# A change to a kernel

A Trainium2 kernel in raw Bass. Each change is traced through the code before it is run; then its result is given, and at the end why.

## The inputs

From the reference program:

~~~python
D_MODEL = 1024
BATCH = 1
SEQ = 512
DEPTH = 2
HEAD_DIM = 64
A_Q_HEADS = 8
A_KV_HEADS = 2
A_RADIUS = 128
B_HEADS = 4
B_V_DIM = 2 * HEAD_DIM
C_PATTERNS = ((128, 1), (512, 4), (2048, 16))
C_HEADS = 8
D_HEADS = 8
D_Q_RANK = 384
D_KV_RANK = 256
D_NOPE = 64
D_ROPE = 32
D_V = 64
ROPE_THETA = 10000.0
N_BRANCH = 4
BRANCH_WIDTH = 512
D_FF = 2816
CONV_WIDTH = 3
Q_BLOCK = 128
EPS = 1e-6
NEG = -1e30
IN_SPLITS = (
    A_Q_HEADS * HEAD_DIM,
    A_KV_HEADS * HEAD_DIM,
    A_KV_HEADS * HEAD_DIM,
    2 * B_HEADS * HEAD_DIM,
    2 * B_HEADS * HEAD_DIM,
    B_HEADS * B_V_DIM,
    3 * len(C_PATTERNS) * C_HEADS * HEAD_DIM,
    D_Q_RANK,
    D_KV_RANK,
    D_ROPE,
    N_BRANCH * D_MODEL,
)
N_IN = sum(IN_SPLITS)
kernel_name = "hybrid_gated_parallel_attn_encoder"
_drawn_inputs = setup_inputs
def setup_inputs(seed: int = 0) -> dict:
    key = jax.random.key(seed)
    ks = iter(jax.random.split(key, 40))
    f32 = jnp.float32
    L = DEPTH
    def nrm(shape, scale):
        return jax.random.normal(next(ks), shape, f32) * scale
    def gain(shape):
        return 1.0 + nrm(shape, 0.05)
    x = jax.random.normal(next(ks), (BATCH, SEQ, D_MODEL), f32)
    positions = (jnp.arange(SEQ, dtype=jnp.int32)[None, :]
                 + jax.random.randint(next(ks), (BATCH, 1), 0, 4096, dtype=jnp.int32))
    return {
        "x": x,
        "positions": positions,
        "norm1_g": gain((L, D_MODEL)),
        "w_in": nrm((L, D_MODEL, N_IN), D_MODEL ** -0.5),
        "a_q_norm": gain((L, HEAD_DIM)),
        "a_k_norm": gain((L, HEAD_DIM)),
        "a_sink": nrm((L, A_Q_HEADS), 0.5),
        "b_q_norm": gain((L, HEAD_DIM)),
        "b_k_norm": gain((L, HEAD_DIM)),
        "b_lam_q1": nrm((L, B_HEADS, HEAD_DIM), 0.1),
        "b_lam_k1": nrm((L, B_HEADS, HEAD_DIM), 0.1),
        "b_lam_q2": nrm((L, B_HEADS, HEAD_DIM), 0.1),
        "b_lam_k2": nrm((L, B_HEADS, HEAD_DIM), 0.1),
        "b_subln_g": gain((L, B_V_DIM)),
        "c_q_norm": gain((L, HEAD_DIM)),
        "c_k_norm": gain((L, HEAD_DIM)),
        "d_cq_norm": gain((L, D_Q_RANK)),
        "d_ckv_norm": gain((L, D_KV_RANK)),
        "d_w_uq": nrm((L, D_Q_RANK, D_HEADS * (D_NOPE + D_ROPE)), D_Q_RANK ** -0.5),
        "d_w_ukv": nrm((L, D_KV_RANK, D_HEADS * (D_NOPE + D_V)), D_KV_RANK ** -0.5),
        "d_q_norm": gain((L, D_NOPE + D_ROPE)),
        "d_k_norm": gain((L, D_NOPE + D_ROPE)),
        "w_branch": nrm((L, N_BRANCH, BRANCH_WIDTH, D_MODEL), BRANCH_WIDTH ** -0.5),
        "w_o": nrm((L, D_MODEL, D_MODEL), D_MODEL ** -0.5),
        "norm2_g": gain((L, D_MODEL)),
        "ffn_w_up": nrm((L, D_MODEL, 2 * D_FF), D_MODEL ** -0.5),
        "ffn_conv_w": nrm((L, CONV_WIDTH, 2 * D_FF), CONV_WIDTH ** -0.5),
        "ffn_conv_b": nrm((L, 2 * D_FF), 0.01),
        "ffn_w_down": nrm((L, D_FF, D_MODEL), D_FF ** -0.5),
    }
def setup_inputs(seed=0):
    import zlib
    import numpy as np
    out = dict(_drawn_inputs(seed))
    spreads = {}
    factors = {'a_q_norm': 7.418,
     'a_k_norm': 6.591,
     'a_sink': 8.0,
     'c_q_norm': 6.926,
     'c_k_norm': 6.854,
     'd_cq_norm': 8.0,
     'd_ckv_norm': 8.0,
     'd_q_norm': 8.0,
     'd_k_norm': 8.0,
     'ffn_conv_b': 5.657}
    for name, (base, spread) in spreads.items():
        noise = np.random.default_rng([zlib.crc32(name.encode()), seed]).standard_normal(out[name].shape)
        drawn = base * np.exp(spread * noise) if base else spread * noise
        out[name] = jnp.asarray(drawn.astype(out[name].dtype))
    for name, factor in factors.items():
        out[name] = (out[name] * factor).astype(out[name].dtype)
    return out
~~~

## The kernel

This version passes the check below. Parts that the changes do not touch are left out, as marked.

~~~python
import math
from contextlib import ExitStack
import numpy as np
import concourse.bass as bass
from concourse import mybir
F32 = mybir.dt.float32
F32R = mybir.dt.float32r
I32 = mybir.dt.int32
ALU = mybir.AluOpType
ACT = mybir.ActivationFunctionType
AXX = mybir.AxisListType.X
P = 128
DM, SEQ, DEPTH = 1024, 512, 2
TT = SEQ // P
DC = DM // P
HD = 64
# ... lines 17 to 20 left out
RES = 4
QR, KVR, NOPE, ROPE, DV = 384, 256, 64, 32, 64
# ... lines 23 to 30 left out
ROW = dict(norm1=0, norm2=8, cq=16, ckv=19, subln=21, aq=22, ak=23, bq=24, bk=25, cqn=26, ckn=27, dq=28, dk=29)
# ... lines 32 to 36 left out
C_SLOPES = [[2.0 ** (-8.0 * (j * 8 + i + 1) / 24) for i in range(8)] for j in range(3)]
def shape_constants():
# ... lines 39 to 48 left out
    for c in range(4):
        for half in range(2):
            rows = slice(64 * half, 64 * half + 64)
# ... lines 52 to 63 left out
class Signal:
    def __init__(self, handle, before, each, unit=1):
        self.handle, self.before, self.each, self.unit, self.n = handle, before, each, unit, 0
    def at(self, layer, k):
        return self.handle, self.unit * (layer * self.each + self.before + k)
    def up(self, own=None):
        self.n += 1
        if own is not None:
            own.last, own.k = self, self.n
        return self.handle, self.unit
class Own:
    def __init__(self, last, k=0):
        self.last, self.k = last, k
    def done(self, layer):
# ... lines 78 to 87 stand in the diff
    with ctx:
        _build(nc, io, ctx)
def _build(nc, io, ctx):
# ... lines 91 to 93 left out
    def signal(name, before=0, unit=1):
        s = Signal(ctx.enter_context(nc.semaphore(name)), before, EACH.get(name, 0), unit)
        signals[name] = s
        return s
# ... lines 98 to 106 left out
    rows = sb("rows", [P, 3, P])
# ... lines 108 to 115 left out
    stat = sb("stat", [P, 16, 32])
# ... lines 117 to 120 left out
    stage = work[:, 0:2048].rearrange("p (t n) -> p t n", t=4)
    sq = work[:, 2048:3072].rearrange("p (s n) -> p s n", s=2)
# ... lines 123 to 127 left out
    AD = 4096
# ... lines 129 to 138 left out
    merged = work[:, AD + 11776:AD + 15872].rearrange("p (c n) -> p c n", c=8)
# ... lines 140 to 144 left out
    gates = work[:, AD + 6144:AD + 8192].rearrange("p (t n) -> p t n", t=4)
# ... lines 146 to 156 left out
    raw_landed = [signal("raw_landed0", unit=16), signal("raw_landed1", unit=16)]
    hi_split = signal("hi_split")
    tile_split = signal("tile_split", before=2)
    tile_used = signal("tile_used", before=1)
# ... lines 161 to 167 stand in the diff
    tp_act = signal("tp_act", before=2)
    tp_dve = signal("tp_dve", before=2)
    s_ready = signal("s_ready")
    s_biased = signal("s_biased", before=1)
    p_ready = signal("p_ready")
    o_ready = signal("o_ready")
# ... lines 174 to 180 left out
    merged_sum = signal("merged_sum")
    merged_hi = signal("merged_hi")
    merged_lo = signal("merged_lo")
    conv_mid = signal("conv_mid")
    e_ready = signal("e_ready")
    hidden_val = signal("hidden_val")
    hidden_hi = signal("hidden_hi")
# ... lines 188 to 194 stand in the diff
    small_in = sem("small_in")
    setup_in = sem("setup_in")
# ... lines 197 to 202 left out
    rows_clear = sem("rows_clear")
# ... lines 204 to 249 left out
        for cb in range(2):
# ... lines 251 to 258 left out
    def all_keys(u):
        return 0, TT, TT // 2
    def near_keys(u):
# ... lines 262 to 265 left out
    def parameter_rows(layer):
        at = bass.ds(layer, 1)
        for name, key in (("norm1_g", "norm1"), ("norm2_g", "norm2"), ("d_cq_norm", "cq"), ("d_ckv_norm", "ckv"),
                          ("b_subln_g", "subln")):
            src = io[name][at].rearrange("a (r c) -> (a r) c", c=P)
# ... lines 271 to 278 stand in the diff
        yield rows[0:88, 1, :], conv_w[0:88, :]
        yield rows[0:44, 2, :], conv_w[88:132, :]
        yield rows[44:88, 2, :], io["ffn_conv_b"][at].rearrange("a (r c) -> (a r) c", c=P)
# ... lines 282 to 285 left out
    def _(sp):
        for dst, src in ((work[:, 512:1024].bitcast(I32), io["positions"][0, :].partition_broadcast(P)),
                         (work[:, 256:260].bitcast(I32), io["positions"].rearrange("a (t p) -> p (a t)", p=P)),
                         (work[:, 260:264].bitcast(I32), io["positions"].rearrange("a (p r) -> p (a r)", r=RES)),
# ... lines 290 to 295 stand in the diff
        with layers(sp) as l:
            for k, (pieces, chunks, cols, _last) in enumerate(weight_tiles(l)):
                sp.wait_ge(*tile_split.at(l, k - 1))
                dst = raw[:, k % 2, 0:chunks * cols].rearrange("p (c n) -> p c n", c=chunks)
                for at, n, src in pieces:
                    sp.dma_start(dst[:, :, at:at + n], src).then_inc(*(raw_landed[k % 2]).up())
        sp.wait_ge(*pj_dve.at(DEPTH, 0))
        sp.dma_start(io["y"].rearrange("a (t p) n -> p (a t) n", p=P), x_sb).then_inc(out_done, 16)
# ... lines 304 to 331 left out
    def _(pe):
        mm = nc.tensor.matmul
        pe.wait_ge(small_in, 16 * 4)
        with layers(pe) as l:
            n_tile, n_group, n_unit, n_normed = [0], [0], [0], [0]
# ... lines 337 to 391 left out
            def norm_transposes():
# ... lines 393 to 395 left out
                for c in range(DC):
# ... lines 397 to 405 left out
                    dst = norm_bank(g0, c)
# ... lines 407 to 433 left out
            def attention(n, scores_of, values_of, keys=all_keys, started=0, tile_out=None):
                if not started:
                    transposed_out()
                    pe.wait_ge(*pj_act.at(l, taken[pj_act]))
                first, group = n_unit[0], {}
                for step in range(started, n + 3):
                    if step < n:
                        if step >= 2:
                            pe.wait_ge(*s_biased.at(l, first + step - 1))
                        score(step, scores_of)
                    if 2 <= step < n + 2:
                        u = step - 2
                        pe.wait_ge(*p_ready.at(l, first + u + 1))
                        group[u] = n_group[0]
                        lo, hi, _mid = keys(u)
                        transposes([probs[:, u % 2, P * k:P * k + P] for k in range(lo, hi)], at=lo)
                    if step >= 3:
                        u = step - 3
                        pe.wait_ge(*tp_act.at(l, group[u] + 1))
                        pe.wait_ge(*tp_dve.at(l, group[u] + 1))
                        if u >= 2:
                            pe.wait_ge(*o_out.at(l, first + u - 1))
                        elif started and u == 0:
                            pe.wait_ge(*pj_act.at(l, taken[pj_act]))
                            pe.wait_ge(*pj_dve.at(l, taken[pj_dve]))
                        for out, st, mv, start, stop in values_of(u, OB[u % 2], probsT[:, u % 2, :]):
                            last = mm(out, st, mv, start=start, stop=stop)
                        last.then_inc(*o_ready.up())
                    if tile_out and step >= 12 and (step - 12) % 8 == 0:
                        tile_out((step - 12) // 8)
                n_unit[0] += n
                holder[2] = holder[3] = (o_out, n_unit[0])
# ... lines 466 to 527 left out
            attention(32, lambda u, out: [(out[:], qD[0:DQK, u % 8, P * (u // 8):P * (u // 8) + P], kD[0:DQK, u % 8, :])],
                      dense_values(lambda u, k: vD[:, k, DV * (u % 8):DV * (u % 8) + DV], DV),
                      tile_out=lambda t: normed_transposes(out_tiles(t)))
# ... lines 531 to 537 left out
            attention(32, a_scores,
                      dense_values(lambda u, k: vA[:, k, HD * ((u % 8) // 4):HD * ((u % 8) // 4) + HD], HD, near_keys),
                      keys=near_keys, started=2, tile_out=lambda t: normed_transposes(out_tiles(t)))
# ... lines 541 to 551 left out
            for cb in range(2):
                block(4, tokens_out(H), pj_dve,
                      before=lambda i, b: pe.wait_ge(*merged_lo.at(l, 2 * i + 2)) if cb == 0 and b == 0 else None)
            chunks_out = norm_transposes()
            hidden = 0
            for group in UP_GROUPS:
                for b in range(group):
                    block(4, features_out(H), pj_dve, before=chunks_out if hidden == 0 and b == 0 else None)
                for cb in range(2):
                    block(group, tokens_out(G), pj_dve,
                          before=lambda i, b: pe.wait_ge(*hidden_lo.at(l, hidden + 2 * i + 2)) if cb == 0 and b == 0 else None)
                hidden += 2 * group
    @block_.scalar
# ... lines 565 to 571 stand in the diff
            a(bias_b[:, t, :], work[:, 1024:1536], ACT.Abs, bias=stat[:, 0, t:t + 1]).then_inc(setup_act, 1)
        for r in range(RES):
            a(work[:, 2048 + P * r:2048 + P * r + P], work[:, 1024:1536].rearrange("p (i r) -> p r i", r=RES)[:, r, :], ACT.Abs,
# ... lines 575 to 578 left out
        a(trig[:, 1, :, :].rearrange("p t n -> p (t n)"), trig_abs, ACT.Sin).then_inc(setup_act, 1)
        act.wait_ge(x_in, 16)
# ... lines 581 to 587 stand in the diff
                act.wait_ge(*pj_ready.at(l, n_ready[0]))
                return PJ[(n_ready[0] - 1) % 4]
            def group():
                n_group[0] += 1
                act.wait_ge(*tp_ready.at(l, n_group[0]))
                return TP[(n_group[0] - 1) % 2]
            L = bass.ds(l, 1)
            def direct(dst, src):
                act.dma_start(dst, src, allow_slow_non_contiguous=True).then_inc(*direct_in.up())
            keep = x_keep.rearrange("(t p) n -> p t n", p=P)
            def staged_squares(width, extra=None, view=lambda s: s, before=None):
                for t in range(4):
                    if before is not None:
# ... lines 601 to 623 stand in the diff
                act.wait_ge(*own.done(l))
                a(dst, src[:, :].rearrange("p (c n) -> p c n", c=4), ACT.Copy, **kw).then_inc(*tp_act.up(own))
            def squares(added):
                for half in range(2):
                    for t in range(4):
                        act.wait_ge(*pj_dve.at(l, added + 4 * half + t + 1))
# ... lines 630 to 648 left out
            def attention(n, started=0, tile_out=None, keys=all_keys, **kw):
                first = n_unit[0]
                for step in range(started, n + 3):
                    if 2 <= step < n + 2:
                        u = step - 2
                        lo, _hi, mid = keys(u)
                        src = group()
                        if u >= 2:
                            act.wait_ge(*o_ready.at(l, first + u - 1))
                        a(probsT[:, u % 2, P * lo:P * mid], src[:, P * lo:P * mid], ACT.Copy).then_inc(*tp_act.up(own))
                    if step < n:
                        exps(step, keys=keys, **kw)
                    if tile_out and step >= 12 and (step - 12) % 8 == 0:
                        tile_out((step - 12) // 8)
                n_unit[0] += n
            def gates_out():
# ... lines 665 to 668 left out
                for m in range(4):
                    src = ready()
                    act.wait_ge(*own.done(l))
                    a(gates[:, m, :], src[:, :], ACT.Tanh, scale=0.5).then_inc(*pj_act.up(own))
            def branch_skipped():
                n_ready[0] += 4
                n_dve[0] += 4
            def gates_and_branch(order, start=lambda: None):
                for cb in range(2):
# ... lines 678 to 683 stand in the diff
                return gTh[:, 0:4, P * t:P * t + P]
            squares(-8)
            src = group()
            act.wait_ge(*own.done(l))
            a(prm[:, 0:NROW], src[:, 0:NROW], ACT.Copy).then_inc(*act_step.up(own))
            act.wait_ge(*own.done(l))
            a(prm[:, NROW:NROW + 88], src[:, P:P + 88], ACT.Copy).then_inc(*tp_act.up(own))
            norm_out(ROW["norm1"])
            act.dma_start(keep, x_sb).then_inc(*x_moved.up())
            for n, name in enumerate(("d_q_norm", "d_k_norm")):
                direct(rope_rows[:, n, :], io[name][L, NOPE:DQK].broadcast_to([P, ROPE]))
            direct(sink[:], io["a_sink"][L, :].broadcast_to([P, 8]))
# ... lines 696 to 703 stand in the diff
                    act.wait_ge(*x_moved.at(l, 1))
                    act.wait_ge(*gains_in.at(l, 1))
                if j == 1:
                    act.wait_ge(*o_out.at(l, 32))
                    act.dma_start(c0_keep.rearrange("(t p) n -> p t n", p=P), oN).then_inc(*c0_moved.up())
                    for n in range(2):
                        act.dma_start(c0_stats[n].rearrange("(t p) h -> p t h", p=P),
                                      stat[:, 12 + n, :].rearrange("p (t h) -> p t h", t=4)).then_inc(*c0_moved.up())
# ... lines 712 to 718 left out
                if j == 1:
                    act.wait_ge(*c0_moved.at(l, 3))
                    act.dma_start(oC[:, 0, :, :], c0_keep.rearrange("(p r) n -> p r n", r=RES)).then_inc(*c0_moved.up())
                    for n in range(2):
                        act.dma_start(stat[:, 5 + 3 * n, :].rearrange("p (r h) -> p r h", r=RES),
                                      c0_stats[n].rearrange("(p r) h -> p r h", r=RES)).then_inc(*c0_moved.up())
                for t in range(4):
                    half_out(lambda c0, c1: kT[:, c0:c1, P * t:P * t + P], same=prm[:, ROW["ckn"]:ROW["ckn"] + 1])
# ... lines 727 to 733 stand in the diff
                attention(8 if j else 32, started=2, **kw)
            act.wait_ge(*c_diff.at(l, 1))
            act.wait_ge(*own.done(l))
            a(stat[:, 12:15, :], stat[:, 12:15, :], ACT.Exp).then_inc(*c_exp.up(own))
            staged_squares(512, extra=lambda t, src: (vA[:, t, :], src[:, P:2 * P]),
                           before=lambda r: hi_out(gTh[:, 0:4, :].rearrange("p c (i r) -> p r c i", r=RES)[:, r]))
# ... lines 740 to 760 left out
            for hb in range(2):
                staged_squares(512, extra=lambda t, src: (
                    vD[:, t, 256 * hb:256 * hb + 256].rearrange("p (h n) -> p h n", h=4),
                    src[:, :].rearrange("p (h n) -> p h n", h=4)[:, :, NOPE:P]),
                    view=lambda s: s.rearrange("p (h n) -> p h n", h=4)[:, :, 0:NOPE])
# ... lines 766 to 782 left out
            staged_squares(512)
            for t in range(4):
# ... lines 785 to 791 stand in the diff
            act.wait_ge(*o_ready.at(l, n_unit[0]))
            act.wait_ge(*x_moved.at(l, 1))
            act.dma_start(x_sb, keep).then_inc(*x_moved.up())
# ... lines 795 to 829 left out
    def _(dve):
# ... lines 831 to 861 left out
        su(v.tensor_tensor(bias_a, bias_a, bias_b, ALU.add))
        su(v.tensor_tensor(bias_c0, bias_c0, bias_b, ALU.add))
        dist = work[:, 2048:2560].rearrange("p (r n) -> p r n", r=4)
        for n in range(2):
            su(v.tensor_tensor(bias_c12[:, n, :].rearrange("p (r n) -> p r n", r=4), dist,
# ... lines 867 to 873 stand in the diff
                dve.wait_ge(*pj_ready.at(l, n_ready[0]))
                return PJ[(n_ready[0] - 1) % 4]
            def group():
                n_group[0] += 1
                dve.wait_ge(*tp_ready.at(l, n_group[0]))
                return TP[(n_group[0] - 1) % 2]
            def rsqrt(n, means):
# ... lines 881 to 888 left out
                for _i in range(3):
# ... lines 890 to 894 left out
                    v.scalar_tensor_tensor(y, t, 1.5, y, ALU.add, ALU.mult).then_inc(*dve_step.up(own))
            def sums(outs, before=None):
# ... lines 897 to 906 stand in the diff
            def over(col, n):
                return col.unsqueeze(2).to_broadcast([P, col.shape[1], n])
            def head_norm():
# ... lines 910 to 926 stand in the diff
                dve.wait_ge(*tp_act.at(l, n_group[0]))
                dve.wait_ge(*own.done(l))
                v.scalar_tensor_tensor(lo, src[:, :].rearrange("p (c n) -> p c n", c=4), gain_col, hi.bitcast(F32), ALU.mult, ALU.subtract).then_inc(*tp_dve.up(own))
            def normalise():
                dve.wait_ge(*ssum.at(l, n_hi[0] + 8))
# ... lines 932 to 939 left out
            def norm_out(row):
                g0 = n_group[0]
                for c in range(DC):
                    group()
                    src = norm_bank(g0, c)
                    dve.wait_ge(*tp_act.at(l, n_group[0]))
                    v.scalar_tensor_tensor(hTl[:, c, :], src[:, :], prm[:, row + c:row + c + 1], hTh[:, c, :].bitcast(F32), ALU.mult, ALU.subtract).then_inc(*tp_dve.up(own))
            def bias_step(u, biased):
                dve.wait_ge(*s_ready.at(l, n_unit[0] + u + 1))
# ... lines 949 to 955 stand in the diff
                        bias_step(step, biased)
                    if 2 <= step < n + 2:
                        u = step - 2
                        _lo, hi, mid = keys(u)
                        src = group()
                        if u >= 2:
                            dve.wait_ge(*o_ready.at(l, first + u - 1))
                        dve.wait_ge(*tp_act.at(l, n_group[0]))
                        v.tensor_copy(probsT[:, u % 2, P * mid:P * hi], src[:, P * mid:P * hi]).then_inc(*tp_dve.up(own))
                    if step >= 3:
# ... lines 966 to 971 stand in the diff
            def biased_dense(bias_t, slopes, floor=None, head=lambda u: u % 8, keys=all_keys, mins=5):
                def biased(u, src, dst):
                    lo, hi, _mid = keys(u)
# ... lines 975 to 977 left out
                    v.tensor_tensor_reduce(out=dst[:, cols], in0=src[:, cols], in1=bias_t[:, u // 8, cols], scale=slopes[head(u)], scalar=start, accum_out=stat[:, mins, u:u + 1], op0=ALU.add, op1=ALU.min).then_inc(*s_biased.up(own))
# ... lines 979 to 982 left out
            def dense_out(with_sink=False):
                def out(u, src):
                    keep_outputs(u, src)
                    if u % 8 < 7:
                        return
                    t = u // 8
                    den = stat[:, 8, 8 * t:8 * t + 8]
                    if with_sink:
                        dve.wait_ge(*own.done(l))
                        v.tensor_tensor(den, den, stat[:, 11, 8 * t:8 * t + 8], ALU.add).then_inc(*dve_step.up(own))
                    dve.wait_ge(*own.done(l))
                    v.reciprocal(stat[:, 4, 16:24], den).then_inc(*dve_step.up(own))
                    o = heads(otok[:, t % 2, :], 8)
                    dve.wait_ge(*own.done(l))
                    v.tensor_tensor(o, o, over(stat[:, 4, 16:24], HD), ALU.mult).then_inc(*normed.up(own))
                return out
            def tile_steps(t, gain_col=1.0):
                lo_out(gTl[:, 0:4, P * t:P * t + P], gTh[:, 0:4, P * t:P * t + P], gain_col)
# ... lines 1001 to 1017 stand in the diff
                    if cb == 1:
                        start()
# ... lines 1020 to 1031 stand in the diff
            dve.wait_ge(*tp_act.at(l, 1))
            dve.wait_ge(*own.done(l))
            v.tensor_copy(prm[:, NROW + 88:NROW + 176], src[:, 256:344]).then_inc(*tp_dve.up(own))
            dve.wait_ge(*tp_act.at(l, 1))
            for at, n, key in ((0, 4, "aq"), (4, 4, "bq"), (8, 12, "cqn")):
                dve.wait_ge(*own.done(l))
                v.tensor_scalar(gain[:, at:at + n], consts[:, 128 + at:128 + at + n], prm[:, ROW[key]:ROW[key] + 1], None, ALU.mult).then_inc(*dve_step.up(own))
# ... lines 1039 to 1041 left out
            for j in range(3):
# ... lines 1043 to 1047 left out
                if j == 0:
# ... lines 1049 to 1053 left out
                    for n in range(2):
# ... lines 1055 to 1057 left out
                        v.tensor_reduce(lam[:, 4 * n:4 * n + 4], heads(lam_in[:, 2 * n, :], 4), AXX, ALU.add).then_inc(*(lam_dot if n else dve_step).up(own))
                head_norm()
                if j == 0:
                    dve.wait_ge(*lam_exp.at(l, 1))
                    dve.wait_ge(*own.done(l))
                    v.scalar_tensor_tensor(lam[:, 0:4], lam[:, 4:8], lamc[:, 0:1], lam[:, 0:4], ALU.subtract, ALU.subtract).then_inc(*dve_step.up(own))
# ... lines 1064 to 1070 stand in the diff
                    biased = biased_dense(bias_c0, C_SLOPES[0], keys=near_keys, mins=12)
                else:
                    def biased(h, src, dst):
                        for r in range(RES):
                            dve.sem_inc(waits_met, 1)
                            v.tensor_tensor_reduce(out=dst[:, P * r:P * r + P], in0=src[:, P * r:P * r + P], in1=bias_c12[:, j - 1, P * r:P * r + P], scale=C_SLOPES[j][h], scalar=MASKED, accum_out=stat[:, 5 + j, 8 * r + h:8 * r + h + 1], op0=ALU.add, op1=ALU.min).then_inc(*(s_biased if r == 3 else dve_step).up(own))
# ... lines 1077 to 1114 left out
            for t in range(4):
                for dup in range(2):
                    dve.wait_ge(*own.done(l))
                    v.tensor_tensor(kdup[:, t, :].rearrange("p (g d n) -> p g d n", g=2, d=2)[:, :, dup, :], heads(stage[:, t, 0:P], 2), over(stat[:, 2, 2 * t:2 * t + 2], HD), ALU.mult).then_inc(*dve_step.up(own))
                dve.wait_ge(*own.done(l))
                v.tensor_scalar(stage[:, t, 256:512], stage[:, t, 256:512], stat[:, 2, 8 + t:9 + t], None, ALU.mult).then_inc(*normed.up(own))
            for t in range(4):
                src = group()
                dve.wait_ge(*tp_act.at(l, n_group[0]))
                for c in range(2):
# ... lines 1125 to 1131 stand in the diff
                tt(tmp1, x1, sin, ALU.mult).then_inc(*dve_step.up(own))
                dve.wait_ge(*own.done(l))
# ... lines 1134 to 1144 left out
            for t in range(4):
# ... lines 1146 to 1148 left out
                v.tensor_scalar(stage[:, t, 0:QR], stage[:, t, 0:QR], stat[:, 2, t:t + 1], None, ALU.mult).then_inc(*normed.up(own))
            rt = [rope_tmp[:, 64 * n:64 * n + 64].rearrange("p (t n) -> p t n", t=4) for n in range(2)]
            rope(krr[:, :, 0:16], krr[:, :, 16:32], krr[:, :, 0:16], krr[:, :, 16:32], trig[:, 1, :, :], trig[:, 0, :, :], *rt)
            for t in range(4):
                src = group()
                dve.wait_ge(*tp_act.at(l, n_group[0]))
                for c in range(3):
# ... lines 1156 to 1169 stand in the diff
                v.tensor_tensor(rot, rot, rope_rows[:, 0:1, :].unsqueeze(1).to_broadcast([P, 4, 4, ROPE]), ALU.mult).then_inc(*dve_step.up(own))
                cs = [trig[:, n, :, :].unsqueeze(2).to_broadcast([P, 4, 4, 16]) for n in (1, 0)]
# ... lines 1172 to 1178 stand in the diff
                    half_out(lambda c0, c1: qD[0:DQK, 4 * hb + c0:4 * hb + c1, P * t:P * t + P], same=gain[0:DQK, 21:22], m=DQK)
# ... lines 1180 to 1197 stand in the diff
                    half_out(lambda c0, c1: kD[0:DQK, 4 * hb + c0:4 * hb + c1, P * t:P * t + P],
                             same=prm[0:DQK, ROW["dk"]:ROW["dk"] + 1], m=DQK)
            def biased_d(u, src, dst):
                v.tensor_scalar(dst, src[:, :], 1.0, MASKED, ALU.mult, ALU.min, accum_out=stat[:, 5, u:u + 1]).then_inc(*s_biased.up(own))
            attention(32, biased_d, dense_out(), tile_out=tile_steps)
            tile_steps(3)
            head_norm()
# ... lines 1205 to 1214 stand in the diff
                half_out(lambda c0, c1: qT[:, c0:c1, P * t:P * t + P], lambda c: gain[:, 4 + c:5 + c])
            head_norm()
# ... lines 1217 to 1223 stand in the diff
                t, h, m = u // 8, (u % 8) // 2, u % 2
                o = oB[:, t, P * h:P * h + P]
# ... lines 1226 to 1230 left out
                else:
                    dve.wait_ge(*own.done(l))
# ... lines 1233 to 1239 stand in the diff
                dve.wait_ge(*own.done(l))
                v.tensor_reduce(stat[:, 0, 4 * t:4 * t + 4], heads(sq[:, t % 2, :], 4), AXX, ALU.add).then_inc(*dve_step.up(own))
            rsqrt(16, [(0, 16, P)])
            for t in range(4):
                o = heads(oB[:, t, :], 4)
                dve.wait_ge(*own.done(l))
                v.tensor_tensor(o, o, over(stat[:, 2, 4 * t:4 * t + 4], P), ALU.mult).then_inc(*normed.up(own))
# ... lines 1247 to 1295 left out
def kernel(**inputs):
# ... lines 1297 to 1301 left out
    arrays, io = {}, {}
    given = {name: _np.ascontiguousarray(inputs[name]) for name in _INS}
    given.update(shape_constants())
    for name, a in given.items():
        arrays[f"in_{name}"] = a
        io[name] = nc.dram_tensor(f"in_{name}", a.shape, _mybir.dt.from_np(a.dtype), kind="ExternalInput").ap()
    io["y"] = nc.dram_tensor("out_y", (1, SEQ, DM), _mybir.dt.from_np(_np.dtype("float32")), kind="ExternalOutput").ap()
    build(nc, io)
    return _run(nc, [arrays], core_ids=[0]).results[0]["out_y"]
~~~

## The check

Each version is built for the chip and then run in the instruction-level simulator with its race detector on. The run must end, and the outputs must be finite and agree with the reference within bounds. A version can fail by a data race, a semaphore race, a deadlock, NaN or inf, wrong values, a read of memory that it has not written, or a refusal by the build. The simulator fills memory that was never written with NaN and refuses most reads of bytes that still belong to an earlier tile.

## Change 1, to the kernel above

~~~diff
--- before.py
+++ after.py
@@ -78,10 +78,10 @@
         return self.last.at(layer, self.k)
 EACH = dict(
     raw_landed0=119, raw_landed1=119, hi_split=186, tile_split=186, tile_used=132, pj_ready=216, pj_act=108,
-    pj_dve=108, sq_ready=60, sq_used=60, normed=78, tp_ready=237, tp_act=237, tp_dve=237, s_ready=144,
+    pj_dve=108, sq_used=60, normed=78, tp_ready=237, tp_act=237, tp_dve=237, s_ready=144,
     s_biased=144, p_ready=144, o_ready=144, o_out=144, gains_in=1, ssum=16, lam_dot=1, lam_exp=1, c_diff=1,
     c_exp=1, merged_sum=24, merged_hi=8, merged_lo=8, conv_mid=44, e_ready=22, hidden_val=22, hidden_hi=22,
-    hidden_lo=22, act_step=129, dve_step=531, params_in=22, direct_in=8, x_moved=2, c0_moved=6,
+    hidden_lo=22, act_step=189, dve_step=525, params_in=16, direct_in=8, x_moved=2, c0_moved=6,
 )
 def build(nc, io):
     ctx = ExitStack()
@@ -161,7 +161,6 @@
     pj_ready = signal("pj_ready", before=1)
     pj_act = signal("pj_act")
     pj_dve = signal("pj_dve", before=8)
-    sq_ready = signal("sq_ready")
     sq_used = signal("sq_used")
     normed = signal("normed")
     tp_ready = signal("tp_ready")
@@ -188,7 +187,7 @@
     hidden_lo = signal("hidden_lo")
     act_step = signal("act_step", before=1)
     dve_step = signal("dve_step", before=1)
-    params_in = signal("params_in", before=22, unit=16)
+    params_in = signal("params_in", before=16, unit=16)
     direct_in = signal("direct_in", unit=16)
     x_moved = signal("x_moved", unit=16)
     c0_moved = signal("c0_moved", unit=16)
@@ -271,8 +270,8 @@
             yield rows[ROW[key]:ROW[key] + src.shape[0], 0, :], src
         for name, key in (("a_q_norm", "aq"), ("a_k_norm", "ak"), ("b_q_norm", "bq"), ("b_k_norm", "bk"),
                           ("c_q_norm", "cqn"), ("c_k_norm", "ckn")):
-            for half in range(2):
-                yield rows[ROW[key]:ROW[key] + 1, 0, HD * half:HD * half + HD], io[name][at, :]
+            yield (rows[ROW[key]:ROW[key] + 1, 0, :].rearrange("p (a n) -> p a n", a=2),
+                   io[name][at, :].unsqueeze(1).to_broadcast([1, 2, HD]))
         yield rows[ROW["dq"]:ROW["dq"] + 1, 0, 0:NOPE], io["d_q_norm"][at, 0:NOPE]
         yield rows[ROW["dk"]:ROW["dk"] + 1, 0, 0:NOPE], io["d_k_norm"][at, 0:NOPE]
         conv_w = io["ffn_conv_w"][at].rearrange("a k (r c) -> (a k r) c", c=P)
@@ -290,6 +289,9 @@
                          (consts[:], io["k_consts"])):
             sp.dma_start(dst, src, allow_slow_non_contiguous=True).then_inc(small_in, 16)
         sp.dma_start(x_sb, io["x"].rearrange("a (t p) n -> p (a t) n", p=P)).then_inc(x_in, 16)
+        sp.wait_ge(rows_clear, 1)
+        for dst, src in list(parameter_rows(0))[6:]:
+            sp.dma_start(dst, src, allow_slow_non_contiguous=True).then_inc(params_in.handle, params_in.unit)
         for dst, src in ((bias_a, io["k_mask_a"]), (bias_c0, io["k_mask_c0"]),
                          (work[:, 0:256].rearrange("p (m n) -> p m n", m=2), io["k_mask_c12"])):
             sp.dma_start(dst, src).then_inc(setup_in, 16)
@@ -565,7 +567,7 @@
     def _(act):
         a = nc.scalar.activation
         act.wait_ge(rows_clear, 1)
-        for dst, src in parameter_rows(0):
+        for dst, src in list(parameter_rows(0))[:6]:
             act.dma_start(dst, src, allow_slow_non_contiguous=True).then_inc(params_in.handle, params_in.unit)
         act.wait_ge(setup_dve, 4)
         for t in range(4):
@@ -581,7 +583,7 @@
         act.wait_ge(rows_clear, 1)
         act.wait_ge(setup_act, 11)
         with layers(act) as l:
-            n_ready, n_group, n_unit, n_dve, n_merged = [0], [0], [0], [0], [0]
+            n_ready, n_group, n_unit, n_dve, n_merged, n_sq = [0], [0], [0], [0], [0], [0]
             own = Own(act_step)
             def ready():
                 n_ready[0] += 1
@@ -601,23 +603,19 @@
                         before(t)
                     src = ready()
                     if extra is not None:
-                        act.wait_ge(*own.done(l))
                         a(*extra(t, src), ACT.Copy).then_inc(*act_step.up(own))
-                    act.wait_ge(*own.done(l))
+                    if n_sq[0] >= 2:
+                        act.wait_ge(*sq_used.at(l, n_sq[0] - 1))
+                    a(view(sq[:, n_sq[0] % 2, 0:width]), view(src[:, 0:width]), ACT.Square).then_inc(*act_step.up(own))
+                    n_sq[0] += 1
                     a(stage[:, t, 0:width], src[:, 0:width], ACT.Copy).then_inc(*pj_act.up(own))
-                    if sq_ready.n >= 2:
-                        act.wait_ge(*sq_used.at(l, sq_ready.n - 1))
-                    act.wait_ge(*own.done(l))
-                    a(view(sq[:, sq_ready.n % 2, 0:width]), view(stage[:, t, 0:width]), ACT.Square).then_inc(*sq_ready.up(own))
             def half_out(dst, gain_of=None, same=None, m=P):
                 src = group()
                 if same is not None:
-                    act.wait_ge(*own.done(l))
                     a(dst(0, 2), src[0:m, 0:2 * P].rearrange("p (c n) -> p c n", c=2), ACT.Copy, scale=same).then_inc(*tp_act.up(own))
                 else:
                     for c in range(2):
-                        act.wait_ge(*own.done(l))
-                        a(dst(c, c + 1), src[0:m, P * c:P * c + P].unsqueeze(1), ACT.Copy, scale=gain_of(c)).then_inc(*(tp_act if c else act_step).up(own))
+                            a(dst(c, c + 1), src[0:m, P * c:P * c + P].unsqueeze(1), ACT.Copy, scale=gain_of(c)).then_inc(*(tp_act if c else act_step).up(own))
             def hi_out(dst, gain_col=None):
                 kw = {} if gain_col is None else dict(scale=gain_col)
                 src = group()
@@ -678,6 +676,9 @@
                     gates_out()
                     if cb == 1:
                         start()
+                    elif order == 1:
+                        for dst, src in parameter_rows((DEPTH - 1) - l):
+                            act.dma_start(dst, src, allow_slow_non_contiguous=True).then_inc(*params_in.up())
                     branch_skipped()
                     n_merged[0] += 4
             def oT(t):
@@ -696,8 +697,6 @@
             direct(lamc[:], io["k_lam"][L, :].broadcast_to([P, 2]))
             for n, name in enumerate(("b_lam_q1", "b_lam_k1", "b_lam_q2", "b_lam_k2")):
                 direct(lam_in[:, n, :], io[name][L].rearrange("a h n -> a (h n)").broadcast_to([P, 256]))
-            for dst, src in parameter_rows((DEPTH - 1) - l):
-                act.dma_start(dst, src, allow_slow_non_contiguous=True).then_inc(*params_in.up())
             for j in range(3):
                 staged_squares(512)
                 if j == 0:
@@ -727,7 +726,6 @@
                 kw = dict(subs=4, mins=5 + j, sums=8 + j) if j else dict(mins=12, sums=13, keys=near_keys)
                 for t in range(4):
                     src = ready()
-                    act.wait_ge(*own.done(l))
                     a(vB[:, t, :], src[:, :], ACT.Copy).then_inc(*pj_act.up(own))
                     if t < 2:
                         exps(t, **kw)
@@ -785,7 +783,6 @@
                 half_out(lambda c0, c1: kT[:, c0:c1, P * t:P * t + P], same=prm[:, ROW["bk"]:ROW["bk"] + 1])
             for t in range(4):
                 src = ready()
-                act.wait_ge(*own.done(l))
                 a(vB[:, t, :], src[:, :], ACT.Copy).then_inc(*pj_act.up(own))
             gates_and_branch(2, lambda: [exps(u) for u in range(2)])
             attention(32, started=2)
@@ -867,7 +864,7 @@
                                work[:, P * n:P * n + P].unsqueeze(1).to_broadcast([P, RES, P]), ALU.add))
         dve.wait_ge(x_in, 16)
         with layers(dve) as l:
-            n_ready, n_group, n_unit, n_hi = [0], [0], [0], [0]
+            n_ready, n_group, n_unit, n_hi, n_act = [0], [0], [0], [0], [0]
             own = Own(pj_dve)
             def ready():
                 n_ready[0] += 1
@@ -897,10 +894,10 @@
                 for t in range(4):
                     if before is not None:
                         before(t)
-                    dve.wait_ge(*sq_ready.at(l, sq_used.n + 1))
+                    n_act[0] += 1
+                    dve.wait_ge(*pj_act.at(l, n_act[0]))
                     parts = outs(t, sq[:, sq_used.n % 2, :])
                     for k, (dst, src) in enumerate(parts):
-                        dve.wait_ge(*own.done(l))
                         v.tensor_reduce(dst, src, AXX, ALU.add).then_inc(*(sq_used if k == len(parts) - 1 else dve_step).up(own))
             def heads(ap, h, w=None):
                 return ap.rearrange("p (h n) -> p h n", h=h)
@@ -910,17 +907,16 @@
                 sums(lambda t, s: [(stat[:, 0, 8 * t:8 * t + 8], heads(s, 8))])
                 rsqrt(32, [(0, 32, HD)])
                 for t in range(4):
-                    dve.wait_ge(*own.done(l))
+                    if t == 0:
+                        dve.wait_ge(*own.done(l))
                     v.tensor_tensor(heads(stage[:, t, :], 8), heads(stage[:, t, :], 8), over(stat[:, 2, 8 * t:8 * t + 8], HD), ALU.mult).then_inc(*normed.up(own))
             def half_out(dst, gain_of=None, same=None, m=P):
                 src = group()
                 dve.wait_ge(*tp_act.at(l, n_group[0]))
                 if same is not None:
-                    dve.wait_ge(*own.done(l))
                     v.tensor_scalar(dst(2, 4), src[0:m, 2 * P:4 * P].rearrange("p (c n) -> p c n", c=2), same, None, ALU.mult).then_inc(*tp_dve.up(own))
                 else:
                     for c in (2, 3):
-                        dve.wait_ge(*own.done(l))
                         v.tensor_scalar(dst(c, c + 1), src[0:m, P * c:P * c + P].unsqueeze(1), gain_of(c), None, ALU.mult).then_inc(*(tp_dve if c == 3 else dve_step).up(own))
             def lo_out(lo, hi, gain_col=1.0):
                 src = group()
@@ -949,7 +945,7 @@
                 if u >= 2:
                     dve.wait_ge(*p_ready.at(l, n_unit[0] + u - 1))
                 biased(u, SB[u % 2], scores[:, u % 2, :])
-            def attention(n, biased, out, started=0, keys=all_keys, tile_out=None):
+            def attention(n, biased, out, started=0, keys=all_keys, tile_out=None, merges=()):
                 first = n_unit[0]
                 for step in range(started, n + 3):
                     if step < n:
@@ -966,6 +962,8 @@
                         u = step - 3
                         dve.wait_ge(*o_ready.at(l, first + u + 1))
                         out(u, OB[u % 2][:, 0:256])
+                        if u < len(merges):
+                            merge(*merges[u])
                     if tile_out and step >= 12 and (step - 12) % 8 == 0:
                         tile_out((step - 12) // 8)
                 n_unit[0] += n
@@ -1001,17 +999,18 @@
             def gates_skipped():
                 n_ready[0] += 4
                 n_act[0] += 4
-            def branch_out(order, cb):
+            def branch_out(order, cb, later=()):
                 dve.wait_ge(*pj_act.at(l, n_act[0]))
                 for m in range(4):
                     src = ready()
-                    c = 4 * cb + m
-                    dst = merged[:, c, :] if order == 0 else gates[:, m, :]
-                    dve.wait_ge(*own.done(l))
+                    dst = merged[:, 4 * cb + m, :] if order == 0 else gates[:, m, :]
                     v.scalar_tensor_tensor(dst, gates[:, m, :], 1.0, src[:, :], ALU.add, ALU.mult).then_inc(*pj_dve.up(own))
-                    if order:
-                        dve.wait_ge(*own.done(l))
-                        v.tensor_tensor(merged[:, c, :], merged[:, c, :], dst, ALU.add).then_inc(*merged_sum.up(own))
+                    if order and m not in later:
+                        merge(cb, m)
+            def merge(cb, m):
+                c = 4 * cb + m
+                dve.wait_ge(*own.done(l))
+                v.tensor_tensor(merged[:, c, :], merged[:, c, :], gates[:, m, :], ALU.add).then_inc(*merged_sum.up(own))
             def gates_and_branch(order, start=lambda: None):
                 for cb in range(2):
                     gates_skipped()
@@ -1020,12 +1019,11 @@
                     if cb == 1 and order == 3:
                         for c in range(4):
                             merged_split(c)
-                    branch_out(order, cb)
+                    branch_out(order, cb, later=(2, 3) if cb == 1 and order < 3 else ())
             def merged_split(c):
                 dve.wait_ge(*merged_hi.at(l, c + 1))
                 dve.wait_ge(*own.done(l))
                 v.scalar_tensor_tensor(hTl[:, c, :], merged[:, c, :], 0.5, hTh[:, c, :].bitcast(F32), ALU.mult, ALU.subtract).then_inc(*merged_lo.up(own))
-            n_act = [0]
             normalise()
             dve.wait_ge(*params_in.at(l, 0))
             src = group()
@@ -1064,7 +1062,7 @@
                 for t in range(4):
                     half_out(lambda c0, c1: kT[:, c0:c1, P * t:P * t + P], same=prm[:, ROW["ckn"]:ROW["ckn"] + 1])
                 n_ready[0] += 12
-                n_act[0] += 12
+                n_act[0] += 4
                 if j == 0:
                     def keep(u, src):
                         v.tensor_copy(oN[:, u // 8, HD * (u % 8):HD * (u % 8) + HD], src[:, 0:HD]).then_inc(*o_out.up(own))
@@ -1125,7 +1123,6 @@
                     dve.wait_ge(*own.done(l))
                     v.scalar_tensor_tensor(gTl[:, LAT_KV + c, P * t:P * t + P], src[:, 256 + P * c:384 + P * c], prm[:, ROW["ckv"] + c:ROW["ckv"] + c + 1], gTh[:, LAT_KV + c, P * t:P * t + P].bitcast(F32), ALU.mult, ALU.subtract).then_inc(*(tp_dve if c else dve_step).up(own))
             n_ready[0] += 4
-            n_act[0] += 4
             def rope(out1, out2, x1, x2, cos, sin, tmp1, tmp2, last=dve_step):
                 tt = v.tensor_tensor
                 dve.wait_ge(*own.done(l))
@@ -1156,14 +1153,14 @@
                     dve.wait_ge(*own.done(l))
                     v.scalar_tensor_tensor(gTl[:, LAT_Q + c, P * t:P * t + P], src[:, P * c:P * c + P], prm[:, ROW["cq"] + c:ROW["cq"] + c + 1], gTh[:, LAT_Q + c, P * t:P * t + P].bitcast(F32), ALU.mult, ALU.subtract).then_inc(*(tp_dve if c == 2 else dve_step).up(own))
             n_ready[0] += 4
-            n_act[0] += 4
             gates_skipped()
             for hb in range(2):
                 sums(lambda t, s: [(stat[:, 0, 4 * t:4 * t + 4], heads(s[:, 0:384], 4))])
                 rsqrt(16, [(0, 16, DQK)])
                 for t in range(4):
                     q = heads(stage[:, t, 0:384], 4)
-                    dve.wait_ge(*own.done(l))
+                    if t == 0:
+                        dve.wait_ge(*own.done(l))
                     v.tensor_tensor(q, q, over(stat[:, 2, 4 * t:4 * t + 4], DQK), ALU.mult).then_inc(*dve_step.up(own))
                 rot = stage[:, :, 0:384].rearrange("p t (h n) -> p t h n", h=4)[:, :, :, NOPE:DQK]
                 dve.wait_ge(*own.done(l))
@@ -1172,7 +1169,6 @@
                 tmp = [rope_tmp[:, 256 * n:256 * n + 256].rearrange("p (t h n) -> p t h n", t=4, h=4) for n in range(2)]
                 rope(rot[:, :, :, 0:16], rot[:, :, :, 16:32], rot[:, :, :, 0:16], rot[:, :, :, 16:32], *cs, *tmp, last=normed)
                 n_ready[0] += 4
-                n_act[0] += 4
                 if hb == 0:
                     branch_out(0, 0)
                 for t in range(4):
@@ -1180,18 +1176,17 @@
             gates_skipped()
             for hb in range(2):
                 sums(lambda t, s: [(stat[:, 0, 4 * t:4 * t + 4], heads(s, 4)[:, :, 0:NOPE])])
-                for t in range(4):
-                    dve.wait_ge(*own.done(l))
-                    v.tensor_scalar(stat[:, 0, 4 * t:4 * t + 4], stat[:, 0, 4 * t:4 * t + 4], stat[:, 4, 8 + t:9 + t], None, ALU.add).then_inc(*dve_step.up(own))
+                total = stat[:, 0, 0:16].rearrange("p (t h) -> p t h", t=4)
+                dve.wait_ge(*own.done(l))
+                v.tensor_tensor(total, total, over(stat[:, 4, 8:12], 4), ALU.add).then_inc(*dve_step.up(own))
                 rsqrt(16, [(0, 16, DQK)])
                 for t in range(4):
                     k = heads(stage[:, t, :], 4)
-                    dve.wait_ge(*own.done(l))
+                    if t == 0:
+                        dve.wait_ge(*own.done(l))
                     v.tensor_tensor(k[:, :, 0:NOPE], k[:, :, 0:NOPE], over(stat[:, 2, 4 * t:4 * t + 4], NOPE), ALU.mult).then_inc(*dve_step.up(own))
-                    dve.wait_ge(*own.done(l))
                     v.tensor_tensor(k[:, :, NOPE:DQK], krr[:, t:t + 1, :].to_broadcast([P, 4, ROPE]), over(stat[:, 2, 4 * t:4 * t + 4], ROPE), ALU.mult).then_inc(*normed.up(own))
                 n_ready[0] += 4
-                n_act[0] += 4
                 if hb == 0:
                     branch_out(0, 1)
                 for t in range(4):
@@ -1205,10 +1200,10 @@
             for t in range(4):
                 half_out(lambda c0, c1: qT[:, c0:c1, P * t:P * t + P], lambda c: gain[:, c:c + 1])
             n_ready[0] += 4
-            n_act[0] += 4
             biased = biased_dense(bias_a, A_SLOPES, floor=lambda u: sink[:, u % 8:u % 8 + 1], keys=near_keys)
             gates_and_branch(1, lambda: [bias_step(u, biased) for u in range(2)])
-            attention(32, biased, dense_out(with_sink=True), started=2, keys=near_keys, tile_out=tile_steps)
+            attention(32, biased, dense_out(with_sink=True), started=2, keys=near_keys, tile_out=tile_steps,
+                      merges=((1, 2), (1, 3)))
             tile_steps(3)
             head_norm()
             for t in range(4):
@@ -1217,7 +1212,7 @@
             for t in range(4):
                 half_out(lambda c0, c1: kT[:, c0:c1, P * t:P * t + P], same=prm[:, ROW["bk"]:ROW["bk"] + 1])
             n_ready[0] += 12
-            n_act[0] += 12
+            n_act[0] += 4
             biased = biased_dense(bias_b, B_SLOPES, head=lambda u: (u % 8) // 2)
             gates_and_branch(2, lambda: [bias_step(u, biased) for u in range(2)])
             def out_b(u, src):
@@ -1233,7 +1228,7 @@
                     v.tensor_tensor(stat[:, 4, 0:1], stat[:, 4, 0:1], lam[:, h:h + 1], ALU.mult).then_inc(*dve_step.up(own))
                     dve.wait_ge(*own.done(l))
                     v.scalar_tensor_tensor(o, src[:, 0:P], stat[:, 4, 0:1], o, ALU.mult, ALU.add).then_inc(*o_out.up(own))
-            attention(32, biased, out_b, started=2)
+            attention(32, biased, out_b, started=2, merges=((1, 2), (1, 3)))
             for t in range(4):
                 dve.wait_ge(*own.done(l))
                 v.tensor_tensor(sq[:, t % 2, :], oB[:, t, :], oB[:, t, :], ALU.mult).then_inc(*dve_step.up(own))
~~~

### Trace

1. Hunks, in order.
- EACH: `sq_ready` dropped, `act_step` 129→189, `dve_step` 531→525, `params_in` 22→16, with its `before` 22→16.
- `parameter_rows`: two half-row DMAs per head gain become one broadcast DMA.
- SP issues items 6 onward of `parameter_rows(0)` after `rows_clear`; ACT issues the first six.
- ACT `staged_squares`: Square now reads PSUM, and the stage Copy comes last, on `pj_act`. `half_out` and `vB` copies lose `own.done`.
- ACT reloads `rows` inside `gates_and_branch(1)` instead of before the `j` loop.
- DVE `sums` waits on `pj_act` by `n_act`. `half_out`, the normalising loops and `branch_out` lose waits.
- Four small adds become one `tensor_tensor`. `merge` is split out, and two merges per order 1 and 2 move into attention.

2. Semaphore totals. `staged_squares` runs 6 times for C, once for A's k/v, once for the q latent, 2+2 for D, once for A's q and 2 for B: 15 calls, 60 tiles. The Square moves from `sq_ready` to `act_step`: 129+60=189. On DVE, 4 adds × 2 `hb` = 8 become 2: 531−6=525. `merged_sum` keeps 3×8=24. These agree with the table.

3. `params_in`. The generator yields 5 + 6 + 2 + 3 = 16 items. Setup: ACT `[:6]` gives 6 and SP `[6:]` gives 10. `at(0,0)` is 16·16=256, every setup increment, so completion order between the two queues does not matter. Layer 0 adds 16 in `elif order == 1` (only cb=0), and `at(1,0)`=512 is the full sum. Could an early reload increment satisfy the 256 wait? ACT reaches the reload only after consuming the parameter group through `group()`, and the printed DVE wait for 256 comes before DVE writes `prm`; the attention work that ACT has then passed depends on it. Closed.

4. Reload of `rows`. The one transposed group holds all three row blocks: ACT reads 0:NROW and P:P+88, DVE reads 256:344. ACT's `tp_ready` wait shows that PE has finished reading `rows`. The later position is still in the same layer, ahead of the next layer's 512 wait.

5. Broadcast DMA shapes. Destination `[1,128]` becomes `[1,2,64]`; the source `[1,64]` is unsqueezed to `[1,1,64]` and broadcast to `[1,2,64]`. A DMA source may repeat elements, and no destination element is named twice. Partition stays dim 0.

6. SP's new wait on `rows_clear`. Positions, consts and x are already issued, but the mask loads on `setup_in` now follow it. Would the producer of `rows_clear` need `setup_in`? Its line is left out; no printed line shows such a cycle.

7. `sq` slots. Trips n=0,1 take no wait; n=2 waits `sq_used` ≥ 1, which frees slot 0; n=59 waits for 58, the sum of tile 57, slot 1. The rule is the old one. The Square now waits before its own `pj_act`. Could DVE need that `pj_act` to give the older `sq_used`? For n=2 DVE waits only the `pj_act` of tile 0, whose Copy is already issued. Tiles 2 and 3 of a call need sums 0 and 1 of that call. DVE's earlier work includes the previous transposes, which ACT itself has passed through its own `group()` waits. No cycle.

8. `pj_act` numbering. ACT raises it 60 for staging, 16 for `vB` (C three times, B once) and 32 for gates: 108. DVE: `sums` 60, `n_act += 4` three times in C and once in B gives 16, `gates_skipped` 8×4=32: 108. Order: in C, q takes 1–4, k 5–8 and v skips 9–12. For D, `gates_skipped()` precedes the `hb` sums, matching the order in which PJ tiles are counted; then `branch_out` waits a count covering gates and q, as before. The deletions of `+= 4` match the calls now counted inside `sums`.

9. Does `pj_act` cover `sq`? Square is issued before the Copy that increments. The Trainium skill's TensorE page says ACT and DVE queues are strict FIFO. The kernel already relies on this form: in `biased` for j≥1, r=0..2 raise `dve_step` and only r=3 raises `s_biased`, without waits between. The PSUM bank is released by the last reader, the Copy.

10. Same-engine read after write on DVE. The Vector page warns that the DRAIN does not make this safe, so each removed wait needs a check. `head_norm` keeps the wait at t=0 after `rsqrt`; t=1..3 touch disjoint `stage` tiles and read the same finished `stat[:, 2]`. The k pair writes columns 0:64 and 64:96, disjoint; `krr` was finished long before. `rot` keeps its wait, and the new `total` add waits on the last reduce; shapes are `[P,4,4]` on both sides. `half_out` reads `gain` or `prm` as scalars written many `own.done` waits earlier.

11. ACT equivalents. `extra`, Square and Copy all read `src` and write different places, with none reading another's output. Square is a legal ACT read of PSUM, with fp32 values equal to the staged copy; the D view `[:, :, 0:NOPE]` applies to 512 columns on both sides. `half_out` writes disjoint chunks.

12. `branch_out`. Each op reads `gates[:, m]` from ACT and a PJ bank. `merge` waits `own.done` before reading `gates[:, m]`, so m=0,1 are safe. Deferred m=2,3 run at steps 3 and 4 after `out(u)`, again with `own.done`. Order 3 passes `()`, and both attentions after orders 1 and 2 pass `merges`, so none is lost and `merged_sum` order is c=4,5,6,7 as before.

13. Lifetime of `gates` during the first attention steps. Columns AD+7168..AD+8192, `gates[:, 2:4]`, are now live past the branch. Which attention buffers share them is on left-out lines. ACT's next `gates_out` comes after that attention; its head is left out, but by then ACT's waits on `o_ready` in that attention, through PE's waits on `o_out`, put it behind DVE work later than u=1.

14. Forecast: counts, numbering and remaining waits agree. The riskiest new access is the delayed read of `gates[:, 2:4]` in `merge`; on value order it is closed by `dve.wait_ge(*own.done(l))`, while its overlay remains unseen. Next is DVE's read of `sq`, closed by `dve.wait_ge(*pj_act.at(l, n_act[0]))`. The version is expected to pass, a data race being the main residual.

Verdict before the run: it passes the check (chance of passing: 77 in 100).

### Result

The version passed the check.

## Why change 1 passed

A near version failed with a data race:

~~~text
RaceCondition: Single-core race (core 0)
READ(s_work) without proper synchronization with prior op WRITE(s_work) which is Activation instruction #52, but this READ is only synchronized with Activation instructions through #51.
Prior Instruction I-21157 : ACT Activation out=[dt.float32@s_work_set+1536:[[19968, 128], [1, 512]]] in=[dt.float32@bank3_set:[[512, 128], [1, 512]], 0, 1, 0] func=ActivationFunctionType.Copy  update:S[pj_act]++1
Current Instruction I-27373 : DVE TensorTensor out=[dt.float32@s_work_set+1536:[[19968, 128], [1, 512]]] in=[dt.float32@s_work_set+1536:[[19968, 128], [1, 512]], dt.float32@s_stat_set+88:[[512, 128], [1, 8], [0, 64]]] op=AluOpType.mult  update:S[normed]++1
~~~

From that version to this one (the hunks that bear on the fault; 12 others are left out):

~~~diff
--- before.py
+++ after.py
@@ -606,7 +605,8 @@
                     if extra is not None:
                         a(*extra(t, src), ACT.Copy).then_inc(*act_step.up(own))
-                    if sq_ready.n >= 2:
-                        act.wait_ge(*sq_used.at(l, sq_ready.n - 1))
-                    a(view(sq[:, sq_ready.n % 2, 0:width]), view(src[:, 0:width]), ACT.Square).then_inc(*sq_ready.up(own))
+                    if n_sq[0] >= 2:
+                        act.wait_ge(*sq_used.at(l, n_sq[0] - 1))
+                    a(view(sq[:, n_sq[0] % 2, 0:width]), view(src[:, 0:width]), ACT.Square).then_inc(*act_step.up(own))
+                    n_sq[0] += 1
                     a(stage[:, t, 0:width], src[:, 0:width], ACT.Copy).then_inc(*pj_act.up(own))
             def half_out(dst, gain_of=None, same=None, m=P):
@@ -895,5 +895,6 @@
                     if before is not None:
                         before(t)
-                    dve.wait_ge(*sq_ready.at(l, sq_used.n + 1))
+                    n_act[0] += 1
+                    dve.wait_ge(*pj_act.at(l, n_act[0]))
                     parts = outs(t, sq[:, sq_used.n % 2, :])
                     for k, (dst, src) in enumerate(parts):
~~~

The place most easily broken is `stage`. `staged_squares` now issues the Square from PSUM first and `a(stage[:, t, 0:width], ...)` last, so DVE's later read of `stage` in `head_norm` needs a signal that covers the Copy.

The near version had the same order, but the Square raised `sq_ready` and `sums` waited on `sq_ready`. For t=0 to 2 the wait for the next tile's Square also covers the earlier Copy. Nothing covers the Copy of t=3.

The message shows this: the write at `s_work_set+1536` is `stage[:, 3, :]`, an ACT Copy with `update:S[pj_act]++1`. The reader takes `s_stat_set+88`, which is `stat[:, 2, 24:32]` (64+24), the t=3 multiply of `head_norm`. "Only synchronized with Activation instructions through #51" is likely the Square just before.

Here `sums` runs `dve.wait_ge(*pj_act.at(l, n_act[0]))`, the Copy's own increment. The Square stands earlier on the in-order ACT queue, so `sq` is covered too. In the kernel before the change the Copy came first and the Square, after `own.done`, raised `sq_ready`.

The rule, from the message: a wait orders only the ACT instructions up to the one that raised the awaited value. The FIFO queue is from a skill page.

The trace in hindsight. The forecast was right. Steps 8 and 9 decided it. Recounting `pj_act` gives 60+16+32=108, and `sums` waits for the last ACT instruction of each tile. 

The gap is that step 9 asks only "Does `pj_act` cover `sq`?". Step 10 compares DVE's accesses to `stage` only with other DVE work; the trace never ties DVE's read of `stage` to ACT's Copy, the pair that failed in the near version, and step 14 ranks the delayed `gates` read and the `sq` read instead.

Steps 6 and 13 rested on left-out lines: the producer of `rows_clear`, and the buffers that overlay `gates`. The pass settles both for the simulator: no deadlock and no race. No run on a chip is shown.

To carry over. When two writes of a producer are reordered, or several results share one semaphore, check that the increment the consumer waits on belongs to the last-issued write it later reads or to a later compute instruction of that producer, and test the last loop trip, where no following wait covers it.
